# A change to a kernel

A Trainium2 kernel in raw Bass. Each change is traced through the code before it is run; then its result is given, and at the end why.

## The inputs

From the reference program:

~~~python
D_MODEL = 1024
BATCH = 1
SEQ = 1024
DEPTH = 1
HEAD_DIM = 64
SWA_HEADS = 8
SWA_KV_HEADS = 2
SWA_WINDOW = 128
DSA_HEADS = 8
DSA_KV_RANK = 128
IDX_HEADS = 8
IDX_DIM = 64
IDX_TOPK_MAX = 256
DSA_QBLOCK = 128
REL_BUCKETS = 32
REL_MAX_DIST = 128
N_SELF_HEADS = SWA_HEADS + DSA_HEADS
MEM_LEN = 256
MEM_HEADS = 4
MEM_HEAD_DIM = D_MODEL // MEM_HEADS
D_FF = 4 * D_MODEL
DN_ALPHA = (2.0 * DEPTH) ** 0.25
DN_BETA = (8.0 * DEPTH) ** -0.25
LN_EPS = 1e-5
NEG_INF = -1e30
IN_SPLITS = (SWA_HEADS * HEAD_DIM,
             SWA_KV_HEADS * HEAD_DIM,
             SWA_KV_HEADS * HEAD_DIM,
             DSA_HEADS * HEAD_DIM,
             DSA_KV_RANK,
             IDX_HEADS * IDX_DIM,
             IDX_DIM,
             IDX_HEADS)
D_IN = sum(IN_SPLITS)
MIX_WIDTH = (SWA_HEADS + DSA_HEADS) * HEAD_DIM
GRID_W = 64
CTX_LEN = 256
N_MIXERS = 2
M_HEADS = 4
M_DV = D_MODEL // M_HEADS
M_DK = M_DV // 2
M_CHUNK = 128
F_GROUPS = 8
F_GROUP_DIM = D_MODEL // F_GROUPS
def setup_inputs(seed=0):
    out = dict(first_inputs(seed))
    for name, value in second_inputs(seed + 1).items():
        if name != "x":
            out[name + "_2"] = value
    return out
def setup_inputs(seed=0):
    import zlib
    import numpy as np
    out = dict(_drawn_inputs(seed))
    spreads = {}
    factors = {'b_in': 4.199,
     'swa_sinks': 22.079,
     'dsa_kv_norm_g': 6.282,
     'idx_k_ln_g': 5.163,
     'idx_k_ln_b': 8.0,
     'b_o': 2.748,
     'xa_bq': 52.223,
     'xa_bkv': 4.273,
     'xa_bo': 2.711,
     'b_up': 3.939,
     'b_down': 2.961,
     'ffn_conv_b_2': 7.803}
    for name, (base, spread) in spreads.items():
        noise = np.random.default_rng([zlib.crc32(name.encode()), seed]).standard_normal(out[name].shape)
        drawn = base * np.exp(spread * noise) if base else spread * noise
        out[name] = __import__('jax').numpy.asarray(drawn.astype(out[name].dtype))
    for name, factor in factors.items():
        out[name] = (out[name] * factor).astype(out[name].dtype)
    return out
~~~

## The kernel

This version passes the check below. Parts that the changes do not touch are left out, as marked.

~~~python
from contextlib import ExitStack
import numpy as np
import concourse.bass as bass
from concourse import mybir
F32 = mybir.dt.float32
F32R = mybir.dt.float32r
BF16 = mybir.dt.bfloat16
I32 = mybir.dt.int32
ALU = mybir.AluOpType
ACT = mybir.ActivationFunctionType
AX = mybir.AxisListType
P = 128
D = 1024
T = 1024
NT = T // P
# ... lines 16 to 29 left out
ALPHA = 2.0 ** 0.25
# ... lines 31 to 63 left out
def picking(n):
    return 0 <= n < NT and ORDER[n] >= 2
ADA_SLOTS = [(-1, i) for i in (1, 3, 5, 7)] + [(0, i) for i in range(NH)] + [(n, i) for n in range(1, 7) for i in (4, 5)]
def pick_rounds(n, i):
    g = NH * n + i + NH
    if g < len(FIRST_ROUNDS):
        a = sum(FIRST_ROUNDS[:g])
        return 1, a, a + (FIRST_ROUNDS[g] + 1) // 2, a + FIRST_ROUNDS[g]
    m, r = (n + 2, 0) if i == NH - 1 else (n + 1, 4 * i + 4)
    return (m, r, r + 2, r + 4) if picking(m) else None
def shared_jobs(n, i):
# ... lines 75 to 87 left out
    if k >= 2 and picking(k):
# ... lines 89 to 116 left out
def build_program(nc, I, out):
    with ExitStack() as ctx:
# ... lines 119 to 130 left out
        XR, XR_r = sb_twice("x_rows", [P, NT, D])
        XT, XT_r = sb_twice("x_cols", [P, KC, T])
        WB, WB_r = zip(*[sb_twice(f"weights{i}", [P, KC, BW]) for i in range(2)])
        MSK = nc.alloc_sbuf_tensor_at("mask_rows", [P, 2, T], BF16, offset=nc.sbuf_base - 4 * KC * BW)
        Q, Q_r = sb_twice("wide", [P, 8, T])
        ROW = sb("rows", [P, 3, D])
# ... lines 137 to 149 left out
        PSf = PS[:, :, :].rearrange("p a b -> p (a b)")
        def view(base, at, shape):
            n = int(np.prod(shape))
            v = base[:, at:at + n]
            if len(shape) == 1:
                return v
            if len(shape) == 2:
                return v.rearrange("p (a b) -> p a b", a=shape[0])
            return v.rearrange("p (a b c) -> p a b c", a=shape[0], b=shape[1])
        def over_last(v, n):
            return v.unsqueeze(2).to_broadcast([v.shape[0], v.shape[1], n])
        def over_mid(v, n):
            return v.unsqueeze(1).to_broadcast([v.shape[0], n, v.shape[1]])
        XTf = XT[:, :, :].rearrange("p a b -> p (a b)")
        XRf = XR[:, :, :].rearrange("p a b -> p (a b)")
        Qf = Q[:, :, :].rearrange("p a b -> p (a b)")
        ROWf = ROW[:, :, :].rearrange("p a b -> p (a b)")
        stf = st[:, :, :].rearrange("p a b -> p (a b)")
        iqT = view(R, 0, (4, T))
        kaT = view(R, 4096, (2, T))
        ikT = view(R, 6144, (T,))
        cT = view(R, 7168, (T,))
        cR = view(R, 8192, (NT, RANK))
        misc = view(R, 9216, (NT, MISC))
        SB = view(EX, 0, (NH, 2 * P))
        LG = view(R, 11840, (2, T))
        PT = view(R, 13888, (16, P))
        RL = view(EX, 2048, (2, T))
# ... lines 178 to 183 stand in the diff
        cnt, need, side, begun, edge, limit, over = [ROWf[:, 2848 + i:2849 + i] for i in range(7)]
        limit_i, over_i = limit.bitcast(I32), over.bitcast(I32)
        QL = view(XTf, 7168, (NH, P))
        WB1f = WB[1][:, :, :].rearrange("p a b -> p (a b)")
        WB0f = WB[0][:, :, :].rearrange("p a b -> p (a b)")
        PS_T = view(WB1f, T, (2, 4, P))
        modr = view(WB1f, 2 * T, (2, 3, ADA_Q))
        adaw = view(WB0f, 0, (2, KC, ADA_W))
        wuk = view(ROWf, 0, (NH, DH))
        wukT = view(ROWf, 512, (4, P))
        wuv = view(ROWf, 1024, (NH, DH))
        mrow = view(ROWf, 1536, (MISC,))
        kvg = view(ROWf, 1864, (RANK,))
        ikg = view(ROWf, 1992, (2, DH))
        far = view(ROWf, 2120, (NH,))
        sink = view(ROWf, 2128, (NH,))
        mx = view(ROWf, 2136, (NH,))
        nm = view(ROWf, 2144, (NH,))
        den = view(ROWf, 2152, (NH,))
        sd = view(ROWf, 2160, (NH,))
        es = view(ROWf, 2168, (NH,))
        nmd = view(ROWf, 2248, (NH,))
        dend = view(ROWf, 2256, (NH,))
        iwt = view(ROWf, 2184, (NT, NH))
        hot = view(R, 15024, (2, N_BIAS))
        cx = sb("cond", [P, KC, 2])
        relb = view(R, 11840, (2 * NH,))
        vb = view(R, 11904, (2, N_BIAS))
# ... lines 212 to 225 left out
        X_HI = XT_r
        X_LO1 = Q_r
        X_LO2 = [view(v, 0, (KC, BW)) for v in (EX_r[:, :], XR_r[:, :, :].rearrange("p a b -> p (a b)"))]
        H_HI = view(R_r, 0, (4, T))
        H_LO = view(R_r, 4096, (4, T))
        X_LO3 = view(R_r, 0, (KC, T))
        X_LO0 = [view(R_r, at + k * T, (T,)) for at, ks in ((0, 4), (8192, 4)) for k in range(ks)]
        Q_HI, Q_LO = X_HI, X_LO1
# ... lines 234 to 261 left out
        li, lf, bb, uu, tmp, enm, wsr = [view(Qf, i * T, (T,)) for i in range(7)]
        ones = view(Qf, 7 * T, (P,))
        krow = view(Qf, 7 * T + BW, (BW,))
        MM = ROW[:, 0, :]
        SEL = view(ROWf, T, (2 * MH, P))
        KS = view(ROWf, 2 * T, (2, BW))
# ... lines 268 to 271 left out
        qT = view(XRf, 4 * T, (MH, T))
        kT = view(XRf, 0, (MH, T))
# ... lines 274 to 290 left out
        XN = Q
# ... lines 292 to 294 left out
        UU = view(R, 8192, (2, T))
        GG = view(R, 10240, (2, T))
        TC = view(R, 12288, (2, T))
        cw = view(R, 14336, (4, 4))
        XS = view(R, 12288, (4, BW))
        S = {}
        def s(name):
            if name not in S:
                S[name] = sem(name)
            return S[name]
# ... lines 305 to 307 left out
        rows_in, cols_in, own_dve, own_act = s("rows_in"), s("cols_in"), s("own_dve"), s("own_act")
# ... lines 309 to 352 left out
        WO0 = len(blocks)
# ... lines 354 to 411 left out
        def loaded(b):
            return 16 * sum(len(p) for i, (p, _, _) in enumerate(blocks[:b + 1]) if i % 2 == b % 2)
# ... lines 414 to 417 left out
        def _(sp):
            for t in range(NT):
                sp.dma_start(XR[:, t, :], I["x"][0, t * P:t * P + P, :]).then_inc(s(f"x_in{t}"), 16)
                if t == 1:
                    for i, v in enumerate((I["ln_emb_g"], I["ln_emb_b"])):
                        sp.dma_start(ROW[:, i, :], v.partition_broadcast(P)).then_inc(rows_in, 16)
            def load(b):
                if b >= 2:
                    sp.wait_ge(blocks[b - 2][1], blocks[b - 2][2])
                if b in fine:
                    for piece in blocks[b][0]:
                        a, z, src = piece if b < WO0 else (0, cut(WRAW[b % 2], b).shape[2], piece)
# ... lines 430 to 437 left out
                sp.dma_start(cw[:, c % 4, :], I["conv_h"][bass.ds(g * 4 + c, 1)].rearrange("a p c -> p (a c)")).then_inc(done, 16)
            for b in range(WO0):
                load(b)
                if b == 3:
                    sp.dma_start(QB_RAW.rearrange("p (k n) -> p k n", k=KC), cols_of(w_in_w, 768, 768 + HALF)).then_inc(s("qb_in"), 16)
                if b == 1:
                    sp.wait_ge(f_free, FT["vb"] + 2)
                    for g in range(2):
                        sp.dma_start(bias_d[g * NH:g * NH + NH], vb[0:NH, g, :].unsqueeze(1).to_broadcast([NH, P, N_BIAS])
                                     ).then_inc(s("vb_out"), 16)
            def mods_out(n):
                job = ("ada", 3 * n + 2)
                sp.wait_ge(u_free[U_BANK[job]], U_AT[job] + 1)
                dst = mods_d[:, ADA_N * n:ADA_N * n + ADA_N].rearrange("r (a q c) -> r a q c", a=3, q=4)
                for q in range(4):
                    sp.dma_start(dst[:, :, q, :], modr[32 * q:32 * q + 2, n % 2, :, :]).then_inc(s(f"mods_out{n % 2}"), 16)
            sp.wait_ge(f_ready, FT["qb0b"] + 2)
            for n in range(NT):
                for j in range(ADA_N // ADA_W * n, ADA_N // ADA_W * (n + 1)):
                    if j >= 2:
                        sp.wait_ge(u_ready, UJ[("ada", j - 2)] + 1)
                    sp.dma_start(adaw[:, j % 2], cols_of(I["ada_w_2"][0], ADA_W * j, ADA_W * j + ADA_W)).then_inc(s(f"ada_in{j % 2}"), 16)
                if n > 0:
                    mods_out(n - 1)
            mods_out(NT - 1)
            load(WO0)
            for j in range(2):
                sp.wait_ge(s(f"mods_out{j}"), 64 * 4)
# ... lines 466 to 471 stand in the diff
            sp.dma_start(memR, I["mem"][0].rearrange("(t p) d -> p t d", p=P)).then_inc(s("mem_in"), 16)
            sp.dma_start(vrow, I["xa_bkv"][0, D:2 * D].partition_broadcast(P)).then_inc(s("mem_in"), 16)
            for b in range(WO0 + 2, XO0 + 2):
                load(b)
            sp.wait_ge(s("x_oe"), NT)
            sp.dma_start(ctxR, I["ctx_2"][0].rearrange("(t p) d -> p t d", p=P)).then_inc(s("ctx_in"), 16)
            sp.wait_ge(s("gw_zero"), 2)
            for gi in range(2):
                for d in range(2):
                    a = 3072 + 8 * d + 4 * gi
                    sp.dma_start(GW[:, :, 64 * gi + 32 * d:64 * gi + 32 * d + 4], cols_of(m_w, a, a + 4)).then_inc(s("gw_in"), 16)
                    sp.dma_start(gb[32 * d:32 * d + 4, gi:gi + 1], I["m_in_b_2"][0, a:a + 4].rearrange("(p c) -> p c", c=1)).then_inc(s("gw_in"), 16)
            load(XO0 + 2)
            load(XO0 + 3)
            with sp.Fori(0, N_UP) as g:
                for j in range(2):
                    sp.wait_ge(t_ready, g * 16 + (TT["down"] - 8 + 8 * j))
                    sp.dma_start(WRAW[j].rearrange("p (k n) -> p k n", k=KC), I["w_up"][0][:, bass.ds(g * BW + 256 * j, 256)]
                                 .rearrange("(k p) n -> p k n", p=P)).then_inc(w_in[j], 16)
                    sp.dma_start(upb[:, j, :], I["bup_h"][bass.ds(g * 2 + j, 1)]
                                 .rearrange("a p c -> p (a c)")).then_inc(w_in[j], 16)
                for j in range(2):
                    sp.wait_ge(f_ready, g * 8 + (FT["up"] + 4 + 4 * j))
                    sp.dma_start(WRAW[j].rearrange("p (k n) -> p k n", k=4), I["w_down"][0][bass.ds(g * BW, BW), BW * j:BW * j + BW]
                                 .rearrange("(k p) n -> p k n", p=P)).then_inc(w_in[j], 16)
            load(M0)
            for t in range(NT):
                sp.wait_ge(s("ln_done"), 3 * NT + t + 1)
                sp.dma_start(x_d[:, D * t:D * t + D], XR[:, t, :]).then_inc(s(f"x_kept{t}"), 16)
# ... lines 501 to 503 left out
            for j in range(4):
# ... lines 505 to 507 left out
                sp.dma_start(OB[j % 2], I["m_in_b_2"][0, 2048 + DV * j:2304 + DV * j].partition_broadcast(P)).then_inc(s(f"wo_in{j % 2}"), 16)
# ... lines 509 to 519 left out
            for t in range(NT // 2):
                sp.wait_ge(s("x_new"), t + 1)
                sp.dma_start(x_d[:, D * t:D * t + D], XR[:, t, :]).then_inc(s("x_out2"), 16)
# ... lines 523 to 558 left out
            for t in range(NT):
                sp.wait_ge(s("x_new"), NT + t + 1)
                sp.dma_start(out[0, t * P:t * P + P, :], XR[:, t, :]).then_inc(s("out_done"), 16)
            sp.wait_ge(s("out_done"), 16 * NT)
        @block.tensor
        def _(pe):
# ... lines 565 to 608 left out
            every = slice(None)
# ... lines 610 to 612 left out
            def product_t(n0, b0, x_hi, x_lo, ready=None):
                for j in range(4):
                    w = split_weights(b0 + j)
                    for t in range(NT):
                        if j == 0 and ready:
                            ready(t)
                        product(bank_t(n0 + 8 * j + t)[:, 0:HALF], [(pair(x_hi, x_lo, every, k, slice(t * P, t * P + P)),
# ... lines 620 to 630 left out
            def turn_x0(h):
                pe.wait_ge(s("ln_done"), 4 * h + 4)
                for k in range(KC):
                    o = bank(x0_tile(KC * h + k))
                    for j in range(4):
                        m = pe.transpose(o[:, j * P:j * P + P], XR[:, 4 * h + j, k * P:k * P + P], ident[:, :])
                    m.then_inc(f_ready, 1)
            def column_tile(n, b, c, h):
                w = [cut(v[b % 2], b) for v in (WHI, WLO)]
                product(bank(n)[:, 0:BW], [(pair(*w, every, k, slice(c * P, c * P + P)), (XH0[h][:, k, :], XL0[h][:, k, :]))
# ... lines 641 to 665 left out
            for q, (k0, k1) in enumerate(MI_K):
                split_weights(MI0 + q)
                w = [cut(v[(MI0 + q) % 2], MI0 + q) for v in (WHI, WLO)]
                for t in range(NT):
                    n, at = mi_tile(t), slice(t % 4 * P, t % 4 * P + P)
# ... lines 671 to 696 left out
            for h in range(NH):
                hp = slice(DH * (h % 2), DH * (h % 2) + DH)
# ... lines 699 to 720 left out
            def window_logits(m, e):
                o, c0 = shared(("a_log", m, e)), ORDER[m]
                lo, q = max(c0 - 1, 0), slice(c0 * P, c0 * P + P)
                width, r = (c0 + 1 - lo) * P, e % 2
                hp = slice(DH * r, DH * r + DH)
                for c in (2 * (e // 2), 2 * (e // 2) + 1):
                    ins = pe.matmul(o[:, (c % 2) * 256 + 256 - width:(c % 2) * 256 + 256], lhsT=Q[hp, c, q],
# ... lines 728 to 746 left out
            def index_dots(k, h, c):
                o, hp, b = shared(("ix", k, h, c)), slice(DH * (h % 2), DH * (h % 2) + DH), ORDER[k]
# ... lines 749 to 758 left out
            def latent_query(n, r):
                o, q, hp = shared(("query", n, r)), slice(ORDER[n] * P, ORDER[n] * P + P), slice(DH * r, DH * r + DH)
                for j in range(4):
                    ins = pe.matmul(o[:, j * P:j * P + P], lhsT=wukT[hp, j, :], rhs=Q[hp, 4 + j, q], start=True, stop=True)
                ins.then_inc(u_ready, 1)
            def sparse_logits(g):
# ... lines 765 to 774 left out
                if picking(n):
                    pe.wait_ge(s("picked"), n)
                for a in range(0, L, BW):
                    z = min(L, a + BW)
                    o = PS[:, 2 * (g % 2) + a // BW, 0:z - a]
                    ins = pe.matmul(o, lhsT=QL[:, g % NH, :], rhs=cT[:, a:z], start=True, stop=not picking(n))
                    if picking(n):
# ... lines 782 to 828 left out
            product_t(TT["wo"], WO0, Q_HI, Q_LO, lambda t: pe.wait_ge(s("q_lo"), t + 1))
# ... lines 830 to 837 left out
            for j in range(2):
                gemm_f("xk", FT["xk"] + 4 * j, weights(WO0 + 4 + j), range(4), x=memT, halves=1, width=MEM)
            for j in range(2):
                gemm_t(TT["xv"] + 2 * j, weights(WO0 + 6 + j), x=memT, tiles=2)
            transposes("xt1", XR, s("ln_done"), lambda h: NT + 4 * h + 4)
            pe.wait_ge(f_free, FT["xq"])
            for j in range(2):
                for j2 in (2 * j, 2 * j + 1):
                    w = split_weights(XQ0 + j2)
                    for f in range(2):
                        for h in range(2):
                            o = bank(FT["xq"] + 4 * j2 + 2 * f + h)
                            product(o, [(pair(*w, every, k, slice(f * P, f * P + P)),
# ... lines 851 to 854 left out
            def memory_logits(i, heads):
                for h in heads:
                    for kk in range(2):
                        m = pe.matmul(PS[:, 2 * (i % 2) + h // 2, (h % 2) * MEM:(h % 2) * MEM + MEM],
                                      lhsT=Q[:, 2 * h + kk, i * P:i * P + P], rhs=xkT[:, 2 * h + kk, :],
# ... lines 860 to 888 left out
            product_t(TT["xo"], XO0, Q_HI, Q_LO)
            transposes("xt2", XR, s("ln_done"), lambda h: 2 * NT + 4 * h + 4)
            pe.wait_ge(f_free, FT["up"])
            def up1(g):
                for j in range(2):
                    pe.wait_ge(s("w_lo"), g * 4 + (F1 + 1 + j))
                    for f in range(2):
                        for h in range(2):
                            n = FT["up"] + 4 * j + 2 * f + h
                            pe.wait_ge(f_free, g * 8 + (n - 3))
                            product(PS[:, n % 4, :], [(pair(*W_UP[j], every, k, slice(f * P, f * P + P)),
                                                       pair(X_HI, X_LO1, every, k, slice(h * BW, h * BW + BW))) for k in range(KC)]
                                    ).then_inc(f_ready, 1)
            def down1(g, j, t, n):
                pe.wait_ge(t_free, g * 16 + (n - 3))
                product(PS[:, 4 + n % 4, :], [(pair(H_HI, H_LO, every, k, slice(t * P, t * P + P)),
# ... lines 905 to 1018 left out
            transposes("xtm", XR, s("xr_norm"), lambda h: 4 * h + 4)
# ... lines 1020 to 1028 left out
            for n in range(8):
# ... lines 1030 to 1032 left out
                product(bank(FT["mq"] + n)[:, 0:BW],
                        [(pair(*w, every, k, slice(f * P, f * P + P)), (XM_HI[h][:, k, :], XM_LO[:, k, h * BW:h * BW + BW]))
# ... lines 1035 to 1075 left out
            transposes("yT", Q, s("o_y"), lambda h: 1)
# ... lines 1077 to 1084 left out
            def up2_tile(o, part, h, buf):
                return product(o, [(pair(*W_UP[buf], every, k, slice(part * P, part * P + P)),
# ... lines 1087 to 1111 left out
            def terms2(t, ks, c0, buf):
                return [(pair(H_HI, H_LO, every, hidden_slot(c0 + k), slice(t * P, t * P + P)),
# ... lines 1114 to 1149 left out
        def _(act):
# ... lines 1151 to 1156 left out
            def load_rows(*rows):
                for i, v in rows:
                    act.dma_start(ROW[:, i, :], v.partition_broadcast(P)).then_inc(rows_in, 16)
# ... lines 1160 to 1166 left out
            def split_block(b):
                split(b % 2, loaded(b), width_of(b))
# ... lines 1169 to 1176 left out
            def layer_norm(i, beside=None):
                for t in range(NT + 1):
                    if t < NT:
                        tile_root(i, t)
                    if t >= 1:
                        act.wait_ge(s("ln_half"), NT * i + t)
                        act.activation(XR[:, t - 1, :], XR[:, t - 1, :], ACT.Copy, scale=rs[:, t - 1:t]).then_inc(s("ln_scaled"), 1)
# ... lines 1184 to 1205 left out
            def first_columns(t):
                if t in (3, 5):
                    split_block((t - 3) // 2)
# ... lines 1209 to 1214 left out
            for f in range(3):
                column_out(FT["qa1"] + f, "qa", Q[:, 0:4, :], f, 0)
# ... lines 1217 to 1222 left out
            act.dma_start(mrow[:, 0:P], I["b_in"][0, 640:768].partition_broadcast(P)).then_inc(s("misc_in"), 16)
            act.dma_start(mrow[:, P:2 * P], I["b_in"][0, 1280:1408].partition_broadcast(P)).then_inc(s("misc_in"), 16)
            act.dma_start(mrow[:, 2 * P:MISC], I["b_in"][0, 1920:1992].partition_broadcast(P)).then_inc(s("misc_in"), 16)
            act.dma_start(kvg, I["dsa_kv_norm_g"][0].partition_broadcast(P)).then_inc(s("misc_in"), 16)
            act.dma_start(ikg[:, 0, :], I["idx_k_ln_g"][0].partition_broadcast(P)).then_inc(s("misc_in"), 16)
            act.dma_start(ikg[:, 1, :], I["idx_k_ln_b"][0].partition_broadcast(P)).then_inc(s("misc_in"), 16)
            act.dma_start(wuk, I["dsa_w_uk"][0].rearrange("h c d -> c h d")).then_inc(s("wuk_in"), 16)
            act.dma_start(wuv, I["dsa_w_uv"][0].rearrange("h c d -> c h d")).then_inc(attn_in, 16)
            act.dma_start(sink, I["swa_sinks"][0].partition_broadcast(P)).then_inc(attn_in, 16)
            for i, (f, h) in enumerate(QA_LAST):
                column_out(FT["qa2"] + i, "qa", Q[:, 0:4, :], f, h)
                if i == 3:
                    split_block(2)
            for f in range(4):
                for h in range(2):
                    column_out(FT["iq"] + 2 * f + h, "iq", iqT, f, h)
                    if (f, h) in ((0, 1), (2, 1)):
                        split_block(3 + f // 2)
            for h in range(2):
# ... lines 1242 to 1247 left out
                if h == 0:
                    split_block(MI0)
            empty(FT["ukT"], wukT.rearrange("p a b -> p (a b)"))
            split_block(MI0 + 1)
            split_block(MI0 + 2)
# ... lines 1253 to 1255 left out
            split_block(QB0 + 1)
            root(1, 16)
            act.wait_ge(f_ready, FT["qb1"] + 4)
            for f in range(4):
                column_out(FT["qb1"] + f, "qb", Q[:, 4:8, :], f, 1)
# ... lines 1261 to 1268 left out
            for f in range(2):
                column_out(FT["qb0a"] + f, "qb", Q[:, 4:8, :], f, 0)
# ... lines 1271 to 1273 left out
            for f in range(2):
                column_out(FT["qb0b"] + f, "qb", Q[:, 4:8, :], 2 + f, 0)
# ... lines 1276 to 1282 left out
            def empty_shared(job):
# ... lines 1284 to 1292 left out
                elif kind == "a_out":
                    m, b = ORDER[job[1]], job[2]
                    ins = act.activation(Q[:, b, m * P:m * P + P], o[:, 0:P], ACT.Copy)
# ... lines 1296 to 1298 left out
                elif kind == "d_out":
                    n = ORDER[job[1]]
                    ins = act.activation(Q[:, 4:8, n * P:n * P + P], o.rearrange("p (a b) -> p a b", a=4), ACT.Copy)
# ... lines 1302 to 1321 left out
            for n, i in A_SLOTS:
# ... lines 1323 to 1326 left out
                if 0 <= g - 1 < NH * NT:
                    h, L = (g - 1) % NH, (ORDER[(g - 1) // NH] + 1) * P
                    act.wait_ge(s("d_r"), g)
                    act.activation(LG[:, h % 2, 0:L], LG[:, h % 2, 0:L], ACT.Copy, scale=dend[:, h:h + 1]).then_inc(s("d_n"), 1)
                for place in ("first", "out", "query0"):
                    job(place)
                if 0 <= g < NH * NT:
                    L = (ORDER[n] + 1) * P
                    act.wait_ge(s("d_m"), g + 1)
                    if g >= 2:
                        act.wait_ge(s("d_t"), g - 1)
                    act.activation(LG[:, g % 2, 0:L], PSf[:, 1024 * (g % 2):1024 * (g % 2) + L], ACT.Exp, bias=nmd[:, i:i + 1],
                                   accum_out=dend[:, i:i + 1]).then_inc(s("d_e"), 1)
                if 0 <= g - 1 < NH * NT:
                    h, L = (g - 1) % NH, (ORDER[(g - 1) // NH] + 1) * P
                    act.wait_ge(s("d_t"), g)
                    if g >= 3:
                        act.wait_ge(s("d_o"), g - 2)
                    act.activation(PT[:, 8 * (h % 2):8 * (h % 2) + L // P, :].rearrange("p a b -> p (a b)"),
                                   PSf[:, 2048:2048 + L], ACT.Copy).then_inc(s("d_te"), 1)
                job("ix0")
                if 0 <= g - 2 < NH * NT:
                    h, n2 = (g - 2) % NH, (g - 2) // NH
                    act.wait_ge(s("d_o"), g - 1)
                    if n2 >= 1:
                        act.wait_ge(u_ready, UJ[("d_out", n2 - 1)] + 1)
                    act.activation(OL[:, h, :], PS[:, 6, 0:P], ACT.Copy).then_inc(s("d_oe"), 1)
                for place in ("ix1", "turned", "ada", "query1"):
# ... lines 1355 to 1370 stand in the diff
                if t == 5:
                    for k in range(0, KC, 2):
                        empty(FT["memT"] + k // 2, memT[:, k:k + 2, :].rearrange("p a b -> p (a b)"))
            layer_norm(1, memory_columns)
            for f in range(KC):
                empty(FT["xk"] + f, xkT[:, f, :], bias=cols[:, COLS["xk"][0] + f:COLS["xk"][0] + f + 1], width=MEM)
            split_block(XQ0)
            empty_high("xt1", "x1_hi")
            split_block(XQ0 + 1)
            load_rows((0, I["ln2_g"][0]), (1, I["ln2_b"][0]), (2, I["xa_bo"][0]))
            for f in range(KC):
                for h in range(2):
                    empty(FT["xq"] + 2 * f + h, Q[:, f, BW * h:BW * h + BW], bias=cols[:, COLS["xq"][0] + f:COLS["xq"][0] + f + 1])
                    if 2 * f + h in (5, 9, 13):
                        split_block(XQ0 + 2 + (2 * f + h - 5) // 4)
            for i in range(NT + 1):
                if i >= 1:
                    t = i - 1
                    act.wait_ge(s("x_t"), t + 1)
                    act.activation(XPT[:, t % 2, :], PSf[:, 2048 + 1024 * (t % 2):3072 + 1024 * (t % 2)], ACT.Copy).then_inc(s("x_te"), 1)
                if i < NT:
                    act.wait_ge(s("x_m"), i + 1)
                    for h in range(XH):
                        ins = act.activation(XP[:, i % 2, h * MEM:h * MEM + MEM],
                                             PSf[:, 1024 * (i % 2) + h * MEM:1024 * (i % 2) + h * MEM + MEM], ACT.Exp,
                                             bias=xn[:, i % 2, h:h + 1], scale=XD ** -0.5, accum_out=xd[:, i % 2, h:h + 1])
                    ins.then_inc(s("x_p"), 1)
            split_block(XO0 + 1)
            root(2, 2)
            split_block(XO0 + 2)
            split_block(XO0 + 3)
            layer_norm(2)
            empty_high("xt2", "x_hi")
            load_rows((0, I["ln3_g"][0]), (1, I["ln3_b"][0]), (2, I["b_down"][0]))
# ... lines 1405 to 1422 left out
            def load_rows2(*rows):
                for dst, v in rows:
                    act.dma_start(dst, v.partition_broadcast(P)).then_inc(rows2_in, 16)
# ... lines 1426 to 1436 left out
            def gate_inputs(name, halves, width):
                act.wait_ge(s("gw_in"), 128)
                for h in range(halves):
                    n, at = FT[name] + h, slice(h * width, h * width + width)
# ... lines 1441 to 1506 left out
            split_block(MQ0)
            act.wait_ge(s("g_t"), 1)
            gates(1, T)
            act.wait_ge(s("g_c"), 1)
            for n in range(8):
# ... lines 1512 to 1515 left out
                if n in (1, 5):
                    split_block(MQ0 + 1 if n == 1 else MV0)
            gates_exp(1, T)
            for b in range(MV0 + 1, MO0):
                split_block(b)
# ... lines 1521 to 1533 left out
            split_block(MO0)
            empty_high("yT", "y_hi", scale=lambda k: cols[:, COLS["m_norm"][0] + k:COLS["m_norm"][0] + k + 1])
            for b in range(MO0 + 1, MO0 + 4):
                split_block(b)
            def new_rows(t):
                u = NT + t
                act.wait_ge(s("x_new"), t + 1)
                mark(act.activation(XN[:, t, :], XR[:, t, :], ACT.Square, accum_out=ve[:, u:u + 1]))
                settled()
                act.activation(sdv[:, u:u + 1], ve[:, u:u + 1], ACT.Sqrt, bias=eps_col, scale=1.0 / D).then_inc(s("x_sd"), 1)
            def scale_rows(t):
                act.wait_ge(s("x_rs"), t + 1)
                act.activation(XN[:, t, :], XR[:, t, :], ACT.Copy, scale=rs[:, NT + t:NT + t + 1]).then_inc(s("xn_act"), 1)
# ... lines 1547 to 1616 left out
        def _(dve):
# ... lines 1618 to 1654 left out
            def layer_norm(i, finish, beside=None):
                for t in range(NT + 1):
                    if t < NT:
                        finish(t)
                        tile_stats(t, XR[:, t, :], LN_EPS, False)
                    if t >= 1:
                        tile_rstd(i, t - 1)
                        dve.scalar_tensor_tensor(XR[:, t - 1, :], XR[:, t - 1, :], mv[:, t - 1, 0:1], ROW[:, 0, :],
                                                 ALU.subtract, ALU.mult).then_inc(s("ln_half"), 1)
# ... lines 1664 to 1666 left out
            def first_tile(t):
                if t == 1:
                    dve.wait_ge(rows_in, 32)
                dve.wait_ge(s(f"x_in{t}"), 16)
            def x0_low(i):
                h, k, n = i // KC, i % KC, x0_tile(i)
                dve.wait_ge(s("x0_hi"), i + 1)
                dve.tensor_tensor(XL0[h][:, k, :], PS[:, n % 4, :], XH0[h][:, k, :], ALU.subtract).then_inc(f_free, 1)
# ... lines 1675 to 1695 left out
            for t in range(NT):
                mark(dve.tensor_scalar(cR[:, t, :], misc[:, t, P:2 * P], rs[:, t:t + 1], None, ALU.mult))
                mark(dve.tensor_scalar(ikn[:, t, 0:DH], misc[:, t, 2 * P:2 * P + DH], mv[:, NT + t, 0:1],
                                       rs[:, NT + t:NT + t + 1], ALU.subtract, ALU.mult))
# ... lines 1700 to 1729 left out
            def pick_mask(m, w, v):
# ... lines 1731 to 1743 left out
                dve.tensor_tensor(MSK[:, m % 2, 0:w], above[:, 0:w], equal[:, 0:w], ALU.subtract).then_inc(s("picked"), 1)
# ... lines 1745 to 1765 left out
            def window_max(m):
# ... lines 1767 to 1775 left out
                dve.tensor_tensor(sd, sink, mx, ALU.subtract).then_inc(s("a_m"), 1)
# ... lines 1777 to 1798 left out
            dve.wait_ge(s("attn_in"), 16 * 7)
            mark(dve.tensor_tensor(bias[:, NH:2 * NH, :], bias[:, NH:2 * NH, :], over_last(far, 2 * P), ALU.subtract))
            settled()
            for n, i in A_SLOTS:
                g, m = NH * n + i, n + 1
                if 0 <= g < NH * NT:
                    b = ORDER[n]
                    L = (b + 1) * P
                    dve.wait_ge(s("d_l"), g + 1)
                    near = slice(max(b - 1, 0) * P, L)
                    pair = PSf[:, 1024 * (g % 2):1024 * (g % 2) + L]
                    dve.tensor_tensor(pair[:, near], pair[:, near], bias[:, NH + i, (P if b == 0 else 0):], ALU.add).then_inc(s("d_lb"), 1)
                if 0 <= g < NH * NT:
                    dve.wait_ge(s("d_lb"), g + 1)
                    dve.tensor_reduce(nmd[:, i:i + 1], pair, AX.X, ALU.max, negate=True).then_inc(s("d_m"), 1)
                if n >= 0 and picking(n + 2):
                    index_sum(n + 2, i)
                if i == 4 and 0 <= m < NT:
                    window_max(m)
                rounds = pick_rounds(n, i)
                if rounds:
                    pick(rounds[0], rounds[1], rounds[2])
                if i < 4 and 0 <= m < NT:
                    window_scores(m, i)
                if 0 <= g < NH * NT:
                    dve.wait_ge(s("d_e"), g + 1)
                    dve.reciprocal(dend[:, i:i + 1], dend[:, i:i + 1]).then_inc(s("d_r"), 1)
                if rounds:
# ... lines 1827 to 1832 stand in the diff
                    for k in range(KC):
                        n = FT[name] + KC * h + k
                        dve.wait_ge(s(sem_), KC * h + k + 1)
                        if scale is None:
                            dve.tensor_tensor(dst[k][:, v], PS[:, n % 4, :], X_HI[:, k, v], ALU.subtract).then_inc(f_free, 1)
                        else:
                            dve.scalar_tensor_tensor(dst[k][:, v], PS[:, n % 4, :], scale(k), X_HI[:, k, v], ALU.mult,
                                                     ALU.subtract).then_inc(f_free, 1)
            def residual(i, name=None):
                dve.wait_ge(rows_in, 32 + 48 * (i + 1))
                for t in range(NT):
                    if name and t % 4 == 0:
                        dve.wait_ge(f_ready, FT[name] + 2 * t + 8)
                    dve.scalar_tensor_tensor(XR[:, t, :], XR[:, t, :], ALPHA, ROW[:, 2, :], ALU.mult,
                                             ALU.add).then_inc(s("resid"), 1)
            def add_tile(name, i, j, t):
                n = TT[name] + 8 * j + t
                dve.wait_ge(s("resid"), NT * i + t + 1)
                dve.wait_ge(t_ready, n + 1)
                v = XR[:, t, HALF * j:HALF * j + HALF]
                ins = dve.tensor_tensor(v, v, PS[:, 4 + n % 4, 0:HALF], ALU.add)
# ... lines 1854 to 1860 stand in the diff
            layer_norm(1, lambda t: add_tile("wo", 0, 3, t))
            dve.wait_ge(s("mem_in"), 32)
            for j in range(2):
                for t in range(2):
                    n = TT["xv"] + 2 * j + t
                    dve.wait_ge(t_ready, n + 1)
                    dve.tensor_tensor(xv[:, t, BW * j:BW * j + BW], PS[:, 4 + n % 4, :], vrow[:, BW * j:BW * j + BW],
                                      ALU.add).then_inc(t_free, 1)
            x_low("xt1", "x1_hi", X_LO0)
            residual(1, "xt1")
            for i in range(NT + 2):
                if i < NT:
                    dve.wait_ge(s("x_s"), i + 1)
                    mark(dve.tensor_reduce(xm[:, i % 2, :], PSf[:, 1024 * (i % 2):1024 * (i % 2) + 1024]
                                           .rearrange("p (a b) -> p a b", a=XH), AX.X, ALU.max))
                    settled()
                    dve.tensor_scalar(xn[:, i % 2, :], xm[:, i % 2, :], -XD ** -0.5, None, ALU.mult).then_inc(s("x_m"), 1)
                if i >= 2:
                    t = i - 2
                    dve.wait_ge(s("x_o"), t + 1)
                    v = PSf[:, 2048 + 1024 * (t % 2):3072 + 1024 * (t % 2)].rearrange("p (a b) -> p a b", a=8)
                    q = (slice(None), slice(None), slice(t * P, t * P + P))
                    mark(dve.tensor_copy(Q_HI[q], v))
                    settled()
                    dve.tensor_tensor(Q_LO[q], v, Q_HI[q], ALU.subtract).then_inc(s("x_oe"), 1)
                if i < NT:
                    dve.wait_ge(s("x_p"), i + 1)
                    mark(dve.reciprocal(xd[:, i % 2, :], xd[:, i % 2, :]))
# ... lines 1889 to 1924 left out
            residual(2, "xt2")
            dve.wait_ge(s("resid"), 3 * NT)
            def split_hidden(g):
                for m in range(8):
                    dve.wait_ge(s("squared"), g * 8 + (m + 1))
                    at = (slice(None), m // 2, slice(BW * (m % 2), BW * (m % 2) + BW))
                    dve.tensor_copy(H_HI[at], RU[:, m % 4, :]).then_inc(s("h_hi"), 1)
                    dve.wait_ge(s("h_hi"), g * 8 + (m + 1))
                    dve.tensor_tensor(H_LO[at], RU[:, m % 4, :], H_HI[at], ALU.subtract).then_inc(s("hidden1"), 1)
            def add_down(g, m):
                dve.wait_ge(t_ready, g * 16 + (TT["down"] + m + 1))
                v = XR[:, m % 8, BW * (m // 8):BW * (m // 8) + BW]
# ... lines 1937 to 1943 left out
            def finish_down(t):
                at = TT["down"] + 16 * G
                for i, (t2, j) in enumerate(LAST_TILES):
# ... lines 1947 to 1949 left out
                    v = XR[:, t2, BW * j:BW * j + BW]
# ... lines 1951 to 1959 left out
            for t in range(NT):
                dve.wait_ge(s("ln_done"), 3 * NT + t + 1)
                stats(t, XR[:, t, :], 2)
            mean_square(NT, RMS_EPS)
            rstd(NT, 3)
            for t in range(NT):
                dve.wait_ge(s(f"x_kept{t}"), 16)
                dve.tensor_scalar(XR[:, t, :], XR[:, t, :], rs[:, t:t + 1], None, ALU.mult).then_inc(s("xr_norm"), 1)
            g = slice(0, GR)
# ... lines 1969 to 1971 left out
            def gates_abs(i, w):
# ... lines 1973 to 1975 left out
                dve.scalar_tensor_tensor(bb[g, 0:w], tmp[g, 0:w], 2.0, lf[g, 0:w], ALU.mult, ALU.subtract).then_inc(s("g_a"), 1)
            def gates_sum(i, w, steps):
                dve.wait_ge(s("g_l"), i + 1)
                mark(dve.tensor_tensor(lf[g, 0:w], tmp[g, 0:w], enm[g, 0:w], ALU.subtract))
# ... lines 1980 to 1984 left out
                mark(dve.tensor_tensor(uu[g, 0:w], li[g, 0:w], bb[g, 0:w], ALU.subtract))
# ... lines 1986 to 1990 left out
            def gates_max(steps, MM, first, last):
                for k in range(first, last, 2):
# ... lines 1993 to 1996 left out
                    for e, (c, d) in enumerate(steps[k:k + 2]):
# ... lines 1998 to 2003 left out
                        r = slice(32 * d, 32 * d + 4)
                        mark(dve.tensor_tensor(to, bb[r, last:last + 1], MM[r, last:last + 1], ALU.add))
                    settled()
            def gates_end(w, MM):
                mark(dve.tensor_tensor(tmp[g, 0:w], bb[g, 0:w], MM[g, 0:w], ALU.add))
                for d in range(2):
                    r = slice(32 * d, 32 * d + 4)
                    end = MM[r, 0:w].rearrange("p (a b) -> p a b", b=P)[:, :, (0 if d else P - 1)]
                    ins = dve.tensor_tensor(lf[r, 0:w].rearrange("p (a b) -> p a b", b=P), uu[r, 0:w].rearrange("p (a b) -> p a b", b=P),
                                            over_last(end, P), ALU.subtract)
# ... lines 2014 to 2030 left out
            def scan():
                for j, (c, d) in enumerate(X_STEPS):
# ... lines 2033 to 2061 left out
                    for h in range(MH):
                        o = Q[:, c, DV * h:DV * h + DV]
# ... lines 2064 to 2095 left out
            def head_stats(k):
                t = O_TILES[k]
                dve.wait_ge(s("m_h"), 9 + k)
                for h in range(MH):
                    mark(dve.bn_stats(st[:, MH * t + h, :], Q[:, t, DV * h:DV * h + DV]))
# ... lines 2101 to 2104 left out
                u = slice(MH * t, MH * t + MH)
# ... lines 2106 to 2108 left out
            def head_rstd(k):
                u = slice(MH * O_TILES[k], MH * O_TILES[k] + MH)
                dve.wait_ge(s("o_sd"), k + 1)
                mark(dve.reciprocal(rs[:, u], sdv[:, u]))
            def apply_gates(j):
# ... lines 2114 to 2117 left out
                for k, h in todo:
                    t = O_TILES[k]
                    v = Q[:, t, DV * h:DV * h + DV]
# ... lines 2121 to 2145 left out
            gates_abs(1, T)
            values("cv", VX, 2)
            gate_columns(2, 4, 0)
            for i, (c, d) in enumerate(CTX_STEPS):
                for h in range(MH):
                    state_step(i, d, h)
                if i == 0:
                    gates_sum(1, T, X_STEPS)
# ... lines 2154 to 2157 left out
                else:
                    gates_end(T, MM)
# ... lines 2160 to 2183 left out
            def branch_scale(i, t):
                tile_rstd(i, t)
                dve.scalar_tensor_tensor(Q[:, t, :], Q[:, t, :], rs[:, t:t + 1], ROW[:, 0, :], ALU.mult, ALU.mult).then_inc(s("b_norm"), 1)
            def copy_out(j, t):
                n, at = TT["mout"] + 8 * j + t, slice(HALF * j, HALF * j + HALF)
                dve.wait_ge(t_ready, n + 1)
                mark(dve.bn_stats(st[:, 4 * t + j, :], PS[:, 4 + n % 4, 0:HALF]))
                dve.tensor_tensor(Q[:, t, at], PS[:, 4 + n % 4, 0:HALF], ROW[:, 0, at], ALU.mult).then_inc(t_free, 1)
# ... lines 2192 to 2196 left out
            def add_gated(t):
                tile_rstd(4, t)
                dve.wait_ge(t_free, TT["mout"] + 24 + t + 1)
                dve.scalar_tensor_tensor(XR[:, t, :], Q[:, t, :], rs[:, t:t + 1], XR[:, t, :], ALU.mult, ALU.add).then_inc(s("x_new"), 1)
# ... lines 2201 to 2203 left out
            def scale_rows(t):
                dve.wait_ge(s("x_rs"), t + 1)
                dve.tensor_scalar(XN[:, t, :], XR[:, t, :], rs[:, NT + t:NT + t + 1], None, ALU.mult).then_inc(s("xn_dve"), 1)
            def split_columns(i):
# ... lines 2208 to 2215 left out
                dve.tensor_tensor(X_LO2[h][:, k, :], XS[:, i % 4, :], hi, ALU.subtract).then_inc(s("xf_lo"), 1)
# ... lines 2217 to 2246 left out
            def add_down2(g, n, t, j):
                dve.wait_ge(t_ready, g * 16 + (n + 1))
                v = Q[:, t, BW * j:BW * j + BW]
# ... lines 2250 to 2259 left out
            def split_hidden2(g, c):
# ... lines 2261 to 2264 left out
                dve.tensor_tensor(H_LO[:, at, :], TC[:, c % 2, :], H_HI[:, at, :], ALU.subtract).then_inc(s("hidden"), 1)
# ... lines 2266 to 2288 left out
            for t in range(NT + 1):
                if t < NT:
# ... lines 2291 to 2293 left out
                    tile_stats(t, Q[:, t, :], RMS_EPS, True)
# ... lines 2295 to 2297 left out
        def _(pool):
# ... lines 2299 to 2303 left out
            def low(buf, at, width=4 * BW):
                pool.wait_ge(s("w_hi"), at)
                pool.tensor_tensor(WLO[buf][:, 0:width], WRAW[buf][:, 0:width], WHI[buf][:, 0:width], ALU.subtract).then_inc(s("w_lo"), 1)
            def low_block(b):
                low(b % 2, split_count(b), width_of(b))
            def offset(i, beside=None):
                pool.wait_ge(rows_in, 32 + 48 * i)
                for t in range(NT):
                    if i < 3:
                        pool.wait_ge(s("ln_half"), NT * i + min(t + 2, NT))
                    pool.wait_ge(s("ln_scaled"), NT * i + t + 1)
                    pool.tensor_tensor(XR[:, t, :], XR[:, t, :], ROW[:, 1, :], ALU.add).then_inc(s("ln_done"), 1)
                    if beside:
                        beside(t)
            def first_low(t):
                if t in (3, 5):
                    a = P * (t // 4)
                    raw, hi, lo = (cut(v, 0)[:, :, a:a + P] for v in (WRAW[0], WHI[0], WLO[0]))
                    pool.wait_ge(s("w_hi"), 1)
                    pool.tensor_tensor(lo, raw, hi, ALU.subtract).then_inc(s("w_lo_first" if t == 3 else "w_lo"), 1)
            offset(0, first_low)
            for b in range(1, QB0):
                low_block(b)
            pool.wait_ge(s("w_hi"), split_count(QB0))
            pool.tensor_tensor(WLO[QB0 % 2][:, :], QB_RAW, WHI[QB0 % 2][:, :], ALU.subtract).then_inc(s("w_lo"), 1)
            low_block(QB0 + 1)
            def causal(m):
                pool.wait_ge(s("ix_s"), NH * m)
                v = score[:, m % 2, ORDER[m] * P:ORDER[m] * P + P]
                pool.affine_select(out=v, in_=v, compare_op=ALU.is_ge, fill=NEG, base=0,
                                   pattern=[[-1, P]], channel_multiplier=1).then_inc(s("ix_c"), 1)
            causal(1)
            for m in range(NT):
                if m >= 2 and picking(m):
                    causal(m)
                w0 = P if ORDER[m] == 0 else 0
                pool.wait_ge(s("a_d"), m + 1)
# ... lines 2341 to 2352 stand in the diff
            for b in range(XQ0, XO0 + 2):
                low_block(b)
            pool.wait_ge(s("x_oe"), NT)
            pool.memset(GW, 0.0).then_inc(s("gw_zero"), 1)
            pool.memset(gb[0:GR, :], 0.0).then_inc(s("gw_zero"), 1)
            low_block(XO0 + 2)
            low_block(XO0 + 3)
            offset(2)
            pool.wait_ge(s("x_oe"), NT)
            for i in range(4):
                pool.memset(RU[:, i, :], 0.0).then_inc(s("hidden1"), 1)
            with pool.Fori(0, N_UP) as g:
                def square(m):
                    pool.wait_ge(f_free, g * 8 + (FT["up"] + m + 1))
                    v = RU[:, m % 4, :]
                    pool.tensor_tensor(v, v, v, ALU.mult).then_inc(s("squared"), 1)
                low(0, g * 4 + (F1 + 1))
                for m in (0, 1):
                    square(m)
                low(1, g * 4 + (F1 + 2))
                for m in (2, 3, 4, 5):
                    square(m)
                low(0, g * 4 + (F1 + 3))
                for m in (6, 7):
                    square(m)
                low(1, g * 4 + (F1 + 4))
            offset(3)
            pool.wait_ge(s("ln_done"), 4 * NT)
# ... lines 2381 to 2392 left out
            for i in range(4):
                h, k = i // 2, slice(4 * (i % 2), 4 * (i % 2) + 4)
                pool.wait_ge(f_ready, FT["mg"] + h + 1)
                pool.wait_ge(s("xm_hi"), i + 1)
                v = (slice(None), k, slice(h * BW, h * BW + BW))
                pool.tensor_tensor(XM_LO[v], XT[v], XM_HI[h][:, k, :], ALU.subtract).then_inc(s("xm_lo"), 1)
            low_block(MQ0)
            pool.wait_ge(s("g_c"), 1)
            pool.wait_ge(t_free, TT["mv"])
            for i, (c, d) in enumerate(CTX_STEPS):
# ... lines 2403 to 2406 left out
                if i == 1:
                    low_block(MQ0 + 1)
            low_block(MV0)
# ... lines 2410 to 2412 left out
            for b in range(MV0 + 1, MO0):
                low_block(b)
            for t in MK_LAST:
                pool.wait_ge(f_ready if t < 4 else t_ready, m_tile(2, t) + 1)
                v = (slice(None), slice(None), slice(t * P, t * P + P))
# ... lines 2418 to 2430 left out
            def add_branch():
                for t in range(NT):
                    pool.wait_ge(s("b_norm"), t + 1)
                    pool.tensor_tensor(XR[:, t, :], XR[:, t, :], Q[:, t, :], ALU.add).then_inc(s("x_new"), 1)
            for b in range(MO0, MO0 + 4):
                low_block(b)
# ... lines 2437 to 2440 left out
            pool.tensor_tensor(WLO[1][:, :], G0_RAW, WHI[1][:, :], ALU.subtract).then_inc(s("w_lo"), 1)
# ... lines 2442 to 2446 left out
            pool.memset(Q[:, :, :], 0.0).then_inc(s("y_zero"), 1)
# ... lines 2448 to 2468 left out
def host_layout(inputs):
    a = {k: np.ascontiguousarray(v) for k, v in inputs.items() if np.asarray(v).size}
    def col(v):
        return v.reshape(-1, P).T
# ... lines 2473 to 2493 left out
def kernel(**inputs):
# ... lines 2495 to 2500 left out
    out = nc.dram_tensor("out_dram", (1, T, D), F32, kind="ExternalOutput").ap()
# ... lines 2502 to 2504 left out
~~~

## The check

Each version is built for the chip and then run in the instruction-level simulator with its race detector on. The run must end, and the outputs must be finite and agree with the reference within bounds. A version can fail by a data race, a semaphore race, a deadlock, NaN or inf, wrong values, a read of memory that it has not written, or a refusal by the build. The simulator fills memory that was never written with NaN and refuses most reads of bytes that still belong to an earlier tile. The race detector takes semaphore waits and drains, with what follows from them, as order. Queue order serves between TensorE's matmuls and transposes, except in the row-tile case below; on another engine it does not order a compute instruction's write after an earlier compute instruction's read, whatever the distance. It also counts as data races, when nothing orders them, two engines on one PSUM bank and 32-partition quadrant, reads included; two matmuls from different row tiles of one tiling mode into one bank and quadrant; and two Pool instructions in which different Q7 cores both read or both write the same 16 partitions, the cores being counted from each operand's start partition. A wait on an engine's compute instruction covers its earlier compute instructions. Most reads of SBUF or PSUM bytes last written under another tensor's name are refused, padding included.

## Change 1, to the kernel above

~~~diff
--- before.py
+++ after.py
@@ -178,6 +178,7 @@
         bias = view(XTf, 0, (16, 2 * P))
         OL = view(XTf, 4096, (NH, P))
         score = view(XTf, 5120, (2, T))
+        out_row = view(XTf, 5120, (T,))
         above = ROWf[:, 0:512].bitcast(BF16)
         equal = ROWf[:, 1536:2048].bitcast(BF16)
         order = ROWf[:, 2336:2848].bitcast(BF16)
@@ -466,6 +467,8 @@
             for i, (row, part) in enumerate(((0, 0), (0, 1), (0, 3), (0, 4), (1, 0), (1, 1))):
                 sp.dma_start(modc[:, i, :], mods_d[row, D * part:D * part + D].rearrange("(k p) -> p k", p=P),
                              allow_slow_non_contiguous=True).then_inc(s("modc_in"), 16)
+            sp.wait_ge(s("picked"), sum(map(picking, range(NT))))
+            sp.dma_start(out_row, I["b_o"][0].partition_broadcast(P)).then_inc(rows_in, 16)
             for b in U_COUNT:
                 sp.wait_ge(u_free[b], U_COUNT[b])
             load(WO0 + 1)
@@ -1355,16 +1358,17 @@
                     job(place)
                 if i == 4 and 0 <= n + 1 < NT:
                     window_exp(n + 1)
-            split_block(WO0)
+                if (n, i) == (NT - 1, 4):
+                    split_block(WO0)
             for b in U_COUNT:
                 act.wait_ge(u_free[b], U_COUNT[b])
-            load_rows((2, I["b_o"][0]), (0, I["ln1_g"][0]), (1, I["ln1_b"][0]))
+            act.wait_ge(s("resid"), NT)
             for t in range(NT):
                 act.activation(Q_HI[:, :, t * P:t * P + P], Q[:, :, t * P:t * P + P], ACT.Copy).then_inc(s("q_hi"), 1)
-                if t == 1:
-                    split_block(WO0 + 1)
+            split_block(WO0 + 1)
             for j in range(2):
                 act.wait_ge(s(f"mods_out{j}"), 64 * 4)
+            load_rows((0, I["ln1_g"][0]), (1, I["ln1_b"][0]))
             split_block(WO0 + 2)
             split_block(WO0 + 3)
             def memory_columns(t):
@@ -1827,6 +1831,14 @@
                     pick(rounds[0], rounds[2], rounds[3])
                 if i == 5 and 0 <= m < NT:
                     window_sum(m)
+                if n == NT - 1:
+                    if i == 0:
+                        dve.wait_ge(rows_in, 32 + 16)
+                    dve.scalar_tensor_tensor(XR[:, i, :], XR[:, i, :], ALPHA, out_row, ALU.mult, ALU.add).then_inc(s("resid"), 1)
+            for t in range(NT):
+                v = (slice(None), slice(None), slice(t * P, t * P + P))
+                dve.wait_ge(s("q_hi"), t + 1)
+                dve.tensor_tensor(Q_LO[v], Q[v], Q_HI[v], ALU.subtract).then_inc(s("q_lo"), 1)
             def x_low(name, sem_, dst, scale=None):
                 for h in range(2):
                     v = slice(BW * h, BW * h + BW)
@@ -1854,7 +1866,7 @@
                 ins.then_inc(t_free, 1)
                 if j == 3:
                     dve.wait_ge(t_free, n + 1)
-            residual(0)
+            dve.wait_ge(rows_in, 32 + 48)
             for j in range(3):
                 for t in range(NT):
                     add_tile("wo", 0, j, t)
@@ -2341,12 +2353,7 @@
                 for h in (0, 4):
                     pool.tensor_tensor(SB[:, h:h + 4, w0:], SB[:, h:h + 4, w0:], over_last(den[:, h:h + 4], 2 * P - w0), ALU.mult).then_inc(s("a_r"), 1)
             low_block(WO0)
-            for t in range(NT):
-                pool.wait_ge(s("q_hi"), t + 1)
-                v = (slice(None), slice(None), slice(t * P, t * P + P))
-                pool.tensor_tensor(Q_LO[v], Q[v], Q_HI[v], ALU.subtract).then_inc(s("q_lo"), 1)
-                if t == 1:
-                    low_block(WO0 + 1)
+            low_block(WO0 + 1)
             low_block(WO0 + 2)
             low_block(WO0 + 3)
             offset(1)
~~~

### Trace

1. The hunks in order.
 - Views: `out_row = view(XTf, 5120, (T,))`, columns 5120..6143 of XT, the same bytes as `score[:, 0, :]`.
 - SP: waits for `picked`, then a DMA of `b_o` into `out_row`, +16 on `rows_in`.
 - ACT: `split_block(WO0)` moves into slot (7,4); `load_rows` loses row 2 and moves after the `mods_out` waits; a wait on `resid` ≥ 8 is added before the `q_hi` copies; `split_block(WO0 + 1)` moves after them.
 - DVE slots: eight `XR[:, i, :]` updates at n = 7, each +1 on `resid`; then eight `Q_LO` subtractions, +1 on `q_lo`.
 - DVE tail: `residual(0)` becomes a wait on `rows_in` ≥ 80.
 - Pool: the `Q_LO` loop goes, leaving the `low_block` calls.

2. Is `score[0]` dead when the DMA lands? `picking(n)` holds where `ORDER[n] >= 2`, six of eight entries if ORDER permutes the tiles; its line is left out. PE waits `s("picked"), n` for each picking tile, and the first picked tile is m = 1 (`causal(1)`, and `return 1, a, ...`). A total of 6 meets those waits only for n = 1..6, so the other small tile stands at 7. `pick_rounds` gives m = n + 1 through i = 6, so m = 6 ends around slot (5,6). The sixth increment sits on the DVE write of MSK, and a wait on it covers DVE's earlier reads and writes of `score`. Pool's `affine_select` on tile 6 comes before the picking that consumes it. `index_sum(n + 2, i)` runs only for picking tiles, so no seventh write to `score` follows. The overlay is ordered.

3. Does `rows_in` count right? The first two rows give 32. SP's new DMA gives 48, and DVE at (7,0) waits for `32 + 16`. ACT's `load_rows` of two rows gives 80. Could ACT's increments meet the wait for 48? ACT issues them only after `resid` ≥ 8, which DVE raises after that wait. They cannot. The DVE wait `32 + 48` and Pool's `offset(1)` wait of 80 get all five transfers, and `residual(1)` waits 128 = 80 + 48, which the three-row load supplies.

4. Can the wait at (7,0) close a cycle? SP reaches the DMA after `mods_out(7)`, which needs the job `("ada", 23)`. ADA_SLOTS has 4 + 8 + 12 = 24 entries, the last (6,5). ACT empties it in an "ada" place; the exact slot is in left-out lines. ACT can still run through all of slot (7,0), because DVE raises `d_lb`, `d_m` and `d_r` of g = 56 before its new wait at the slot's end: the added lines follow `window_sum`. The emptying therefore has until (7,0) and beyond. `load(WO0)` waits only for block WO0 - 2, consumed earlier. SP's wait for six picks is met at n = 5. No cycle is seen.

5. Does ACT's wait on `resid` ≥ 8 block DVE? DVE raises `resid` at (7,0)..(7,7), the last needing `d_e` of g = 63, which ACT raises inside its loop before the wait. DVE then waits for `q_hi`, which ACT writes next. The chain runs forward. The counter's base for later residuals stays 8, since `residual(0)` is gone and eight updates replace it; `add_tile` with i = 0 asks t + 1 ≤ 8.

6. XT is overwritten by `Q_HI` (X_HI = XT_r). `out_row` is read by the eight DVE updates, and `resid` ≥ 8 covers them. `bias` is read by DVE earlier than those updates. OL and QL are read by PE, and ACT still waits for every `u_free` count plus its own `d_o` waits. `out_row` and `score` are views of one allocation, and SP writes `out_row` through XTf, which DVE reads through the same name.

7. XR: is an early in-place update safe? Its last writer is Pool's `offset(0)`, marked by `ln_done`; PE's `turn_x0` reads it after that, ACT and DVE consume those transposes, and DVE's `x0_low` waits on `x0_hi`. So the PE reads precede the update, and no printed attention line reads XR. The operands are [P, 1024] F32 in SBUF, both from partition 0, legal for VectorE; the Trainium skill's page on VectorE warns of two SBUF inputs in different quadrants, which does not arise here.

8. `Q_LO` on DVE: `tensor_tensor(Q_LO[v], Q[v], Q_HI[v])` is in place on Q. Its wait `q_hi` ≥ t + 1 covers ACT's reads of that slice and ACT's earlier writes of Q. PE's attention reads of Q end before the `u_free` counts. PE's `product_t` waits `q_lo` t + 1, which covers the write whichever engine makes it.

9. Removed Pool waits: `low_block(WO0 + 1)` used to stand behind `q_hi` ≥ 2. It now waits only for `w_hi`. ACT's split of that block comes after the `u_free` waits and all eight `q_hi` copies, so the order is stronger. `low_block(WO0)` can now start at about (7,5).

10. What does the early split touch? The lines for WRAW, WHI and WLO are left out. `adaw` occupies WB0f 0..2047; MSK, PS_T and `modr` are in WB[1]. SP loads WO0 before the `u_free` waits but WO0 + 1 after them, which fits WO0 in buffer 0. By (7,4) ACT has emptied the last ada job, after `u_ready`, so PE's reads of `adaw` are over. `split_block` keeps its own `loaded(b)` wait. Nothing printed shows attention data in buffer 0.

11. ROW rows 0 and 1 (0..2047) are loaded later than before, still after `above`, `equal` (DVE, ordered by `resid`) and `wuk`, `wuv` (PE, by `u_free`). Row 2 is not loaded for this norm, and no remaining line of it reads row 2: the bias comes from `out_row`. The value ALPHA·x + b_o is unchanged.

12. Weighing: counts agree, the waits run forward, and no fault is found. The riskiest new access is SP's write of `out_row` over `score[0]`, closed by `sp.wait_ge(s("picked"), ...)` and, for its end, by `act.wait_ge(s("resid"), NT)`. The residual doubt is the unseen placement of the weight buffers. The forecast is a pass.

Verdict before the run: it passes the check (chance of passing: 82 in 100).

### Result

The version passed the check.

## Why change 1 passed

A near version failed with a data race:

~~~text
RaceCondition: Single-core race (core 0)
READ(rows) without proper synchronization with prior op WRITE(rows) that updates rows_in to 64, but this READ only waited on rows_in >= 48. The prior op is SDMA packets on HWDGE queue of Activation (qActDynamicHW) engines 0,1,2,3,4,5,6,7,8,9,10,11,12,13,14,15 (#17 on engine 0).
Prior Instruction I-13840 : ACT DMACopy wait:S[mods_out1]>=256 out=[dt.float32@rows_set:[[3072, 128], [1, 1024]]] in=[dt.float32@in_ln1_g_dram_set:[[0, 128], [1, 1024]]] queue=qActDynamicHW mode=Copy oob_is_err=True cce_op=AluOpType.bypass single_packet=False ant_dge_precooked=True  update:S[rows_in]+=16
[cut]
~~~

From that version to this one:

~~~diff
--- before.py
+++ after.py
@@ -1867,4 +1867,5 @@
                 if j == 3:
                     dve.wait_ge(t_free, n + 1)
+            dve.wait_ge(rows_in, 32 + 48)
             for j in range(3):
                 for t in range(NT):
~~~

The easiest place to break was the removal of `residual(0)`. It carried the only DVE wait that covered the loads of ROW rows 0 and 1, `dve.wait_ge(rows_in, 32 + 48 * (i + 1))`, which is 80 for i = 0. Its arithmetic moved into the attention slots, where DVE waits only for `32 + 16` = 48, enough for `out_row`. The ln1_g and ln1_b loads follow on ACT, after `act.wait_ge(s("resid"), NT)`, and take `rows_in` to 64 and 80. The added `dve.wait_ge(rows_in, 32 + 48)` puts both before `layer_norm(1)`, whose `scalar_tensor_tensor` reads `ROW[:, 0, :]`.

The near version differs by that one line. Its message names I-13840, the ACT DMA from `in_ln1_g_dram_set` that "updates rows_in to 64", and a read of `rows` that "only waited on rows_in >= 48". The reading instruction is not printed; likely it is that `scalar_tensor_tensor`. Pool's wait for 80 in `offset(1)` cannot help, because Pool works after `ln_half`, which that DVE read produces.

The deciding rule is in the message and in the DMA page of the Trainium skill: once a DMA's full increment has been waited for, its data has landed, and a count short of it does not show that.

On a chip. No chip run of this version is shown, and a pass in the simulator leaves that open.

The trace in hindsight. The forecast was right. Step 3 decided it: 32, 48 and 80, with the DVE wait at `32 + 48` covering both ACT loads; the message's 64 and 48 fit that count. Step 12 ranked the `out_row` overlay as riskiest, while the near run broke at that wait.
Step 10 is false at "`adaw` occupies WB0f 0..2047". SP reads `mods_d` up to column 5120, filled by 24 jobs of ADA_W columns, so ADA_W is at least 214 and `adaw`, 2 × 8 × ADA_W, at least 3424 columns. The conclusion survives: `load(WO0)` follows `mods_out(NT - 1)`, which waits for job 23 to be emptied.
Step 6 is false at "`bias` is read by DVE earlier than those updates": each slot (7, i) reads `bias` before its own update only, so the reads of slots (7,1) to (7,7) follow the first update. All of them precede the eighth, so `resid` ≥ 8 still covers them.
Steps 2, 4, 8 and 10 leaned on left-out lines. The pass settles their doubts for the checker: ORDER, the slot of the last ada job, weight buffer placement.

To carry over. When a block is moved or removed and its wait also covered later reads, list every later reader on that engine and check that some remaining wait reaches the count of the loads it reads, especially after those loads have been moved later.
